# A change to a kernel

A Trainium2 kernel in Tile. Each change is traced through the code before it is run; then its result is given, and at the end why.

## The inputs

From the reference program:

~~~python
D_MODEL = 1024
BATCH = 1
SEQ = 1024
DEPTH = 1
D_PLE = 256
CONV_WIDTH = 4
NORM_EPS = 1e-6
RG_WIDTH = D_MODEL // 2
RG_BLOCKS = 8
RG_BLOCK = RG_WIDTH // RG_BLOCKS
RG_C = 8.0
GDN_HEADS = 8
GDN_DK = 128
GDN_DV = 128
GDN_KEY = GDN_HEADS * GDN_DK
GDN_VAL = GDN_HEADS * GDN_DV
GDN_CHUNK = 64
S5_WIDTH = D_MODEL // 2
S5_GROUP = 16
S5_GROUPS = S5_WIDTH // S5_GROUP
S5_STATE = 64
D_MIX = RG_WIDTH + GDN_VAL + S5_WIDTH
N_IN = 2 * RG_WIDTH + 2 * GDN_KEY + 2 * GDN_VAL + 2 * GDN_HEADS + 2 * S5_WIDTH
kernel_name = 'hymba_style_rglru_gdn_s5_hybrid'
_first_inputs = setup_inputs
_narrow_inputs = setup_inputs
~~~

The reference program's inputs, by name, type and shape:

~~~text
x: float32 [1, 1024, 1024]
p: float32 [1, 1, 1024, 256]
norm_g: float32 [1, 1024]
w_in: float32 [1, 1024, 6160]
rg_conv_w: float32 [1, 4, 512]
rg_conv_b: float32 [1, 512]
rg_w_a: float32 [1, 8, 64, 64]
rg_b_a: float32 [1, 512]
rg_w_x: float32 [1, 8, 64, 64]
rg_b_x: float32 [1, 512]
rg_lambda: float32 [1, 512]
gdn_conv_w: float32 [1, 4, 3072]
gdn_a_log: float32 [1, 8]
gdn_dt_bias: float32 [1, 8]
gdn_norm_g: float32 [1, 128]
s5_a_re: float32 [1, 32, 64]
s5_a_im: float32 [1, 32, 64]
s5_b_re: float32 [1, 32, 64, 16]
s5_b_im: float32 [1, 32, 64, 16]
s5_c_re: float32 [1, 32, 16, 64]
s5_c_im: float32 [1, 32, 16, 64]
s5_d: float32 [1, 512]
s5_log_dt: float32 [1, 32]
s5_w_glu: float32 [1, 512, 512]
s5_b_glu: float32 [1, 512]
w_out: float32 [1, 2048, 1024]
ple_norm_g: float32 [1, 1024]
ple_w_gate: float32 [1, 1024, 1024]
ple_w_proj: float32 [1, 256, 1024]
final_norm_g: float32 [1024]
~~~

## The kernel

This version passes the check below. Parts that the changes do not touch are left out, as marked.

~~~python
import math
from bisect import insort
from contextlib import ExitStack
from inspect import isgenerator
import numpy as np
import concourse.bacc as bacc
import concourse.bass as bass
import concourse.tile as tile
from concourse import bass_utils, mybir
F32 = mybir.dt.float32
F32R = mybir.dt.float32r
AF = mybir.ActivationFunctionType
ALU = mybir.AluOpType
PSUM = bass.MemoryType.PSUM
# ... lines 15 to 18 left out
P = 128
S = 1024
D = 1024
KB = D // P
NT = S // P
# ... lines 24 to 26 left out
SHARED = (3, 7)
SOLVE_G = 8
# ... lines 29 to 33 left out
        self.gen, self.lane, self.room, self.ready, self.prio, self.after, self.done = gen, lane, room, ready, prio, after, False
        self.name = gen.__name__
class Trunk:
# ... lines 37 to 40 left out
    PRIO = dict(squares=2, colsum=2, scale=2, split=2, drain=-1, save=-0.5, conv=1, gates=2, blocks=2, part_g=1, s5_out=1, shift=-1, k_post=1, q_post=1, v_post=-0.5, chain=1, chain_out=-1, finish=1, solve=1, levels=1, glu_prep=0.5, pre=1, glu_post=2, split_late=1, split_soon=-0.5, add=-0.5, ple_norm=2, s5_base=0.5, s5_tables=2, decay=2, decay_late=-1, wstream=-1, mstream=0.5)
    def __init__(self, tc, ins, out):
# ... lines 43 to 49 left out
        self.hleft, self.hdone, self.drains, self.cybusy, self.rawbusy = [KB, KB], set(), [], [], []
# ... lines 51 to 98 left out
    def account(self):
        code = self.nc.cur_bb.bb.instructions
        last = 0.0
        for ins in code[self.seen:]:
# ... lines 103 to 112 left out
            for w, t, r in acc:
                m = self.mem.get(t.name)
                if m is None:
                    m = self.mem[t.name] = {}
                    if hasattr(t, "tag"):
# ... lines 118 to 121 left out
                        old.append(t.name)
# ... lines 123 to 169 left out
    def fill(self, **kw):
# ... lines 171 to 174 left out
    def ps(self, pool, shape, reads=1):
        t = pool.tile(shape, F32, name=self.names[pool])
        self.open[t.name] = [pool, reads]
        return t
    def room(self, pool, n=1):
        return sum(p is pool for p, _ in self.open.values()) + n <= self.bufs[pool]
    def spawn(self, gen, lane, after=(), room=None, prio=None):
        t = Task(gen, lane, room, self.account(), self.PRIO.get(gen.__name__, 0) if prio is None else prio, tuple(after))
        self.tasks.append(t)
        self.tasks.sort(key=lambda z: z.prio)
        return t
    def step(self, t):
# ... lines 187 to 190 left out
        t.after = ()
        try:
            y = next(t.gen)
            if isinstance(y, tuple):
                t.lane, t.room = y
            else:
                t.lane, t.room = y or t.lane, None
        except StopIteration:
            t.done = True
# ... lines 200 to 202 left out
    def when(self, t):
        if not all(a.done for a in t.after):
            return None
        if t.room is not None and not (t.room() if callable(t.room) else self.room(t.room)):
            return None
        ready = max([t.ready] + [a.ready for a in t.after])
        e = {"v": DVE, "a": ACT, "g": POOL}.get(t.lane)
        return ready if e is None else max(ready, self.free.get(e, 0.0) - self.AHEAD[math.ceil(t.prio) + 1])
    def tick(self):
        self.account()
        side, go = 1, True
        while go:
            go = False
            for t in list(self.tasks):
                if t.lane == "pe" and not side:
                    continue
                w = self.when(t)
                if w is not None and w <= self.now:
                    side -= t.lane == "pe"
# ... lines 222 to 224 left out
    def wait(self, cond):
        while not cond():
            self.tick()
            if not cond():
                self.free[PE] = max(self.now, min(z for z in map(self.when, self.tasks) if z is not None))
    def need(self, *tasks):
        self.wait(lambda: all(t.done for t in tasks))
    def slot(self, tag, shape, name, dtype=F32):
        return self.wk.tile(shape, dtype, name=name, tag=tag, bufs=SLOTS[tag])
    def consts(self, pool):
# ... lines 235 to 237 left out
        nc.gpsimd.affine_select(out=c, in_=c, compare_op=ALU.not_equal, fill=1.0, base=0,
# ... lines 239 to 244 left out
        nc.gpsimd.affine_select(out=c, in_=self.ones, compare_op=ALU.is_ge, fill=0.0, base=0,
                                pattern=[[1, P]], channel_multiplier=-1)
        self.upper = c
    def load(self, pool, name, shape, src=None):
        t = pool.tile(shape, F32, name="c_" + name)
        self.nc.sync.dma_start(out=t, in_=self.i[name] if src is None else src)
# ... lines 251 to 273 left out
    def rstd_of(self, pool, ss, scale, eps, n, tag, bufs=2):
        x = pool.tile([P, n], F32, name=tag, bufs=bufs)
        self.nc.vector.tensor_scalar(out=x, in0=ss, scalar1=scale, scalar2=eps, op0=ALU.mult, op1=ALU.add)
        yield "v"
        return (yield from self.rsqrt(pool, x, n, tag, bufs))
# ... lines 279 to 282 left out
    def transpose_split(self, src, hi, lo, pool):
        nc = self.nc
        for q in range(2):
# ... lines 286 to 290 left out
            nc.scalar.copy(out=hi[:, ts], in_=pt)
            yield "v"
            nc.vector.tensor_tensor(out=lo[:, ts], in0=pt, in1=hi[:, ts].bitcast(F32), op=ALU.subtract)
    def norm_x(self, hpool, sp, startup, key):
# ... lines 295 to 298 left out
        H = [slice(0, 512), slice(512, 1024)]
        xt = [self.slot(tag, [P, S], "xt") for tag in ("dec", "dec", "AT", "AT", "raw", "raw", "qT", "qT")]
        there = {}
        for half in range(2):
# ... lines 303 to 314 left out
        def squares(half, box, sums):
            box.append(self.ps(self.psg, [P, 4, KB]))
            for k in range(KB):
# ... lines 318 to 320 left out
                sums.append(self.spawn(colsum(z, box[0], k), "pe", sums[-1:]))
# ... lines 322 to 325 left out
        def scale(half, box, sums):
            yield "v", lambda: len(sums) == KB and all(t.done for t in sums)
# ... lines 328 to 336 left out
            yield "pe", self.psg
            rb = self.ps(self.psg, [P, 512], KB)
            for t in range(4):
                self.mm(out=rb[:, t * P:(t + 1) * P], lhsT=r[:, t:t + 1].to_broadcast([P, P]), rhs=self.ident, start=True, stop=True)
            for k in range(KB):
                self.spawn(split(half, k, rb), "v")
        def split(half, k, rb):
            x, hi, lo = (z[:, H[half]] for z in (xt[k], self.hhi[:, k], self.hlo[:, k]))
# ... lines 345 to 351 stand in the diff
            self.hleft[half] -= 1
        for half in range(2):
            box, sums = [], []
            self.spawn(squares(half, box, sums), "a", room=lambda half=half: there[half, 0] <= self.now and self.room(self.psg))
            self.spawn(scale(half, box, sums), "v", room=lambda sums=sums: len(sums) == KB)
    def weight(self, key):
        nc = self.nc
        src, kb = (self.i["s5_w_glu"][key[1]], 4) if isinstance(key, tuple) else (self.i["w_blk"][key], KB)
        raw = self.wp.tile([P, kb, P], F32, name="wraw", bufs=1)
        nc.sync.dma_start(out=raw, in_=src)
        yield "a"
# ... lines 363 to 370 stand in the diff
    def take(self, key):
        self.need(self.wtask[key])
        if key in self.follow:
            self.fetch(self.follow[key])
        return self.wts.pop(key)
    def drain(self, ps, evac, half):
        r = evac(ps, half, slice(512 * half, 512 * half + 512))
        if isgenerator(r):
            yield from r
    def psum(self):
        self.need(*self.drains[-2:-1])
        return self.psp.tile([P, 512], F32, name="pp")
    def project(self, blk, evac, room=None, then=None):
        whi, wlo = self.take(blk)
        for half in range(2):
            sl = slice(512 * half, 512 * half + 512)
            ps = self.psum()
            n = 0
            for k in range(KB):
                self.wait(lambda: (half, k) in self.hdone)
                for w, h in ((whi, self.hhi), (whi, self.hlo), (wlo, self.hhi)):
                    self.fill(out=ps, lhsT=w[:, k, :], rhs=h[:, k, sl], start=(n == 0), stop=(n == 3 * KB - 1))
                    n += 1
            self.drains.append(self.spawn(self.drain(ps, evac, half), "a", self.drains[-1:], room))
            if then:
                then(half)
    def project_conv(self, blk, wconv, bias, act=None, after=()):
        nc = self.nc
        self.wait(lambda: all(z() for z in self.rawbusy[-2:-1]))
        raw = self.slot("raw", [P, 3 + S], "raw")
        self.rawbusy.append(lambda: all(t.done for t in out))
        y = self.slot("cy", [P, S], "cy")
# ... lines 403 to 408 stand in the diff
                yield
            if act:
                yield "a", lambda: all(t.done for t in after)
                yield from act(y, raw, sl)
        def evac(ps, half, sl):
# ... lines 414 to 426 stand in the diff
        nc = self.nc
        v = nc.vector
        raw = pool.tile([P, KB, 16], F32, name="baraw")
        nc.sync.dma_start(out=raw, in_=self.i["w_ba"])
# ... lines 431 to 436 left out
        nc.scalar.copy(out=wa[:, :, 0:16], in_=raw)
        nc.scalar.copy(out=wb[:, :, 0:16], in_=raw)
        nc.scalar.mul(out=wb[:, :, 16:32], in_=self.ones.rearrange("p (k c) -> p k c", k=KB), mul=0.0)
        yield "v"
        v.tensor_tensor(out=wa[:, :, 16:32], in0=raw, in1=wa[:, :, 0:16].bitcast(F32), op=ALU.subtract)
        bT = self.slot("kT", [32, S], "baT")
        for half in range(2):
            sl = slice(512 * half, 512 * half + 512)
            yield "pe", lambda: not self.hleft[half] and self.room(self.psa)
            ps = self.ps(self.psa, [32, 512])
# ... lines 447 to 454 left out
        ps = self.ps(self.psc, [P, NT, 32])
# ... lines 456 to 462 left out
        NZ = 68
        z = pool.tile([P, NZ], F32, name="spz")
        zh = z[:, :64].rearrange("p (h t) -> p h t", h=8)
        v.tensor_tensor(out=zh, in0=ba[:, :, 8:16].rearrange("p t h -> p h t"),
                        in1=dtb.unsqueeze(2).to_broadcast([P, 8, NT]), op=ALU.add)
        v.tensor_scalar(out=z[:, 64:68], in0=lam, scalar1=-1.0, scalar2=None, op0=ALU.mult)
        na = pool.tile([P, NZ], F32, name="spna")
        v.scalar_tensor_tensor(out=na, in0=z, scalar=-1.0, in1=z, op0=ALU.mult, op1=ALU.min)
        yield "a"
        e = pool.tile([P, NZ], F32, name="spe")
        nc.scalar.activation(out=e, in_=na, func=AF.Exp)
        ea = pool.tile([P, 8], F32, name="ea")
        nc.scalar.activation(out=ea, in_=alog, func=AF.Exp)
# ... lines 476 to 482 stand in the diff
        v.tensor_tensor(out=s, in0=e, in1=d, op=ALU.mult)
        s2 = pool.tile([P, NZ], F32, name="sps2")
        v.tensor_tensor(out=s2, in0=s, in1=s, op=ALU.mult)
        q = pool.tile([P, NZ], F32, name="spq")
# ... lines 487 to 493 left out
        sp = pool.tile([P, NZ], F32, name="sp")
        v.scalar_tensor_tensor(out=sp, in0=q, scalar=2.0, in1=z, op0=ALU.mult, op1=ALU.add)
        g = pool.tile([P, 8, NT], F32, name="gg")
        v.scalar_tensor_tensor(out=g, in0=sp[:, :64].rearrange("p (h t) -> p h t", h=8), scalar=-1.0,
                               in1=ea.unsqueeze(2).to_broadcast([P, 8, NT]), op0=ALU.mult, op1=ALU.mult)
        self.rsc = keep.tile([P, 4], F32, name="rsc")
        self.rsc2 = keep.tile([P, 4], F32, name="rsc2")
        v.tensor_scalar(out=self.rsc, in0=sp[:, 64:68], scalar1=4.0, scalar2=None, op0=ALU.mult)
        v.tensor_scalar(out=self.rsc2, in0=sp[:, 64:68], scalar1=-8.0, scalar2=None, op0=ALU.mult)
        self.beta = keep.tile([P, 64], F32, name="beta")
        v.tensor_scalar(out=self.beta.rearrange("p (h t) -> p h t", h=8), in0=th.rearrange("p t h -> p h t"),
                        scalar1=0.5, scalar2=0.5, op0=ALU.mult, op1=ALU.add)
        gf = g.rearrange("p h t -> p (h t)")
        yield "pe", self.psc
        ps = self.ps(self.psc, [P, 2, 64], 3)
# ... lines 509 to 515 stand in the diff
        yield "a"
        self.egl = keep.tile([P, 64], F32, name="egl")
        nc.scalar.activation(out=self.egl, in_=ps[:, 1, :], func=AF.Exp)
        self.ekd = keep.tile([P, 64], F32, name="ekd")
        nc.scalar.activation(out=self.ekd, in_=df, func=AF.Exp)
        self.egc = keep.tile([P, 64], F32, name="egc")
        nc.scalar.activation(out=self.egc, in_=gc, func=AF.Exp)
        yield "pe", self.psc
        pt = self.ps(self.psc, [64, P])
        self.tr(out=pt, in_=gc, identity=self.ident)
        yield "v"
        self.negc = keep.tile([P, 64], F32, name="negc")
        v.tensor_scalar(out=self.negc, in0=self.egc, scalar1=-1.0, scalar2=None, op0=ALU.mult)
        gr = pool.tile([64, P], F32, name="gr")
        v.tensor_copy(out=gr, in_=pt)
# ... lines 531 to 555 stand in the diff
            self.rw = self.slot("XT", [P, 2, 4, P], "rw")
            nc.gpsimd.memset(self.rw, 0.0)
            yield "d"
            for n, nm in enumerate(("rg_w_a", "rg_w_x")):
                for b in range(2):
# ... lines 561 to 563 left out
    def rg_tile(self, i, after):
        xr, raw, cv = self.project_conv(i, self.rcw[:, i, :], self.rcb[:, i:i + 1])
        box = []
        t = self.spawn(self.rg_post(i, xr, box), "pe", after=cv + after, room=self.psa)
        self.cybusy = [t]
        return t, box
    def rg_gate(self, i, box):
        sg = self.slot("sz", [P, S], "rsg")
        self.project(4 + i, lambda ps, half, sl: self.nc.scalar.activation(out=sg[:, sl], in_=ps, func=AF.Silu))
        box.extend((self.drains[-1], sg))
    def rg_post(self, i, xr, box):
# ... lines 575 to 577 left out
        H = [slice(0, 512), slice(512, 1024)]
        for w in range(2):
            ps = []
            for half in range(2):
                yield "pe", self.psa
                ps.append(self.ps(self.psa, [P, 512]))
                self.mm(out=ps[half], lhsT=self.rw[:, w, i, :], rhs=xr[:, H[half]], start=True, stop=True)
            for half in range(2):
                yield "a"
                nc.scalar.activation(out=(r, gi)[w][:, H[half]], in_=ps[half], func=AF.Sigmoid,
                                     bias=(self.rba, self.rbx)[w][:, i:i + 1])
        yield "a"
        T = self.slot("sz", [P, S], "rT")
        nc.scalar.activation(out=T, in_=r, func=AF.Tanh, scale=self.rsc[:, i:i + 1])
        yield "v"
        nc.vector.tensor_tensor(out=gi, in0=gi, in1=xr, op=ALU.mult)
        yield "a"
        nc.scalar.activation(out=r, in_=r, func=AF.Exp, scale=self.rsc2[:, i:i + 1])
# ... lines 596 to 607 stand in the diff
        nc.vector.tensor_tensor(out=T, in0=T, in1=gi, op=ALU.mult)
        yield
        nc.vector.tensor_tensor_scan(out=r, data0=om, data1=T, initial=0.0, op0=ALU.mult, op1=ALU.add)
        yield "v", lambda: box and box[0].done
        sg = box[1]
# ... lines 613 to 615 left out
    def exp_acc(self, T, x):
        nc = self.nc
        v = nc.vector
        xx = T("x")
        v.tensor_scalar(out=xx, in0=x, scalar1=-87.0, scalar2=None, op0=ALU.max)
        k = T("k")
# ... lines 622 to 625 left out
        th = T("t")
        yield "a"
        nc.scalar.activation(out=th, in_=xx, func=AF.Tanh, scale=0.5)
# ... lines 629 to 631 left out
        q = T("q")
        v.scalar_tensor_tensor(out=q, in0=th, scalar=2.0, in1=xx, op0=ALU.mult, op1=ALU.mult)
        e2 = T("e").bitcast(mybir.dt.int32)
        v.tensor_scalar(out=e2, in0=k, scalar1=127.0, scalar2=8388608.0, op0=ALU.add, op1=ALU.mult)
        e2 = e2.bitcast(F32)
        ex = T("ex")
        v.scalar_tensor_tensor(out=ex, in0=q, scalar=1.0, in1=e2, op0=ALU.add, op1=ALU.mult)
        return ex, q, e2
    def cmul(self, eng, outr, outi, ar, ai, br, bi, t1, t2):
# ... lines 641 to 644 left out
        tt(out=outr, in0=outr, in1=t1, op=ALU.subtract)
        tt(out=outi, in0=ar, in1=bi, op=m)
        tt(out=outi, in0=outi, in1=t2, op=ALU.add)
    def s5_base(self, keep, pool):
# ... lines 649 to 657 left out
        T = lambda n: small[:, next(free), :]
        wide = pool.tile([P, 32, 28], F32, name="s_w", bufs=1)
        yield "v"
        dt, _, _ = yield from self.exp_acc(T, ldt)
        yield
        ar, b = T("s_ar"), T("s_b")
        v.tensor_tensor(out=ar, in0=are, in1=dt, op=m)
        v.tensor_tensor(out=b, in0=aim, in1=dt, op=m)
        er, q, e2 = yield from self.exp_acc(T, ar)
        yield
        em = T("s_em")
        v.tensor_tensor(out=em, in0=q, in1=e2, op=m)
        v.scalar_tensor_tensor(out=em, in0=e2, scalar=-1.0, in1=em, op0=ALU.add, op1=ALU.add)
        k = T("s_k")
# ... lines 672 to 677 left out
        sn, shf = T("s_sn"), T("s_sh")
        yield "a", lambda: not self.hleft[GATE]
        nc.scalar.activation(out=sn, in_=b, func=AF.Sin)
        nc.scalar.activation(out=shf, in_=b, func=AF.Sin, scale=0.5)
        yield "v"
        v.tensor_tensor(out=shf, in0=shf, in1=shf, op=m)
        cs = T("s_cs")
        v.tensor_scalar(out=cs, in0=shf, scalar1=-2.0, scalar2=1.0, op0=m, op1=ALU.add)
        yield
        re, im, t1, t2 = T("s_re"), T("s_im"), T("s_t1"), T("s_t2")
# ... lines 688 to 690 left out
        den = T("s_den")
# ... lines 692 to 699 left out
        kr = keep.tile(sh, F32, name="s_kr")
        ki = keep.tile(sh, F32, name="s_ki")
# ... lines 702 to 704 left out
        v.tensor_tensor(out=t1, in0=t1, in1=t2, op=ALU.subtract)
# ... lines 706 to 714 left out
        for n in (1, 2, 4):
            bc = lambda a: a[:, :, n:n + 1].to_broadcast([P, 32, n])
# ... lines 717 to 719 left out
        K = lambda n, w: keep.tile(sh + [w], F32, name=n)
        Aq, Bq, Ag, Bg = K("s_Aq", 8), K("s_Bq", 8), K("s_Ag", 9), K("s_Bg", 9)
# ... lines 722 to 732 left out
        cpy(Ag[H0], pr[H0])
        ng(Ag[H1], pi[H1])
        ng(Bg[H0], pi[H0])
        ng(Bg[H1], pr[H1])
        self.s5p = (Aq, Bq, Ag, Bg)
        c8, s8 = keep.tile(sh, F32, name="s_c8"), keep.tile(sh, F32, name="s_s8")
        R8 = keep.tile(sh, F32, name="s_R8")
# ... lines 740 to 742 left out
        for _ in range(3):
# ... lines 744 to 746 left out
            v.tensor_tensor(out=c8, in0=c8, in1=t1, op=ALU.subtract)
# ... lines 748 to 751 left out
    def s5_tables(self, i, pool, tabs):
# ... lines 753 to 760 left out
        bre, bim, cre, cim, br, bi, G0 = (w[:, z] for z in range(7))
# ... lines 762 to 764 left out
        G = self.slot("kT", [P, 8, 8, 16], "s_G")
        kr, ki = (a[:, gs].unsqueeze(2).to_broadcast(sh) for a in self.s5k)
        Aq, Bq, Ag, Bg = (a[:, gs, :] for a in self.s5p)
        def outer(o, tt, a, x, b, y, n, eng):
            s4 = [P, 8, n, 16]
            xa = lambda z: z.unsqueeze(2).to_broadcast(s4)
            aa = lambda z: z.unsqueeze(3).to_broadcast(s4)
            eng.tensor_tensor(out=o, in0=xa(x), in1=aa(a), op=m)
            yield
            eng.tensor_tensor(out=tt, in0=xa(y), in1=aa(b), op=m)
            yield
            eng.tensor_tensor(out=o, in0=o, in1=tt, op=ALU.add)
# ... lines 777 to 789 stand in the diff
        Qf = Q.rearrange("p g j c -> p g (j c)")
        Gf = G.rearrange("p g l o -> p g (l o)")
        for q in range(2):
            pool_ = (self.psc, self.pso)[q]
# ... lines 794 to 807 left out
        while n < P:
            bc = lambda a: a[:, :, n - 1:n].to_broadcast([P, 8, n])
# ... lines 810 to 813 left out
        for q in range(2):
            pool_ = (self.psc, self.pso)[q]
            yield "pe", lambda: part.done and part.ready <= self.now and self.room(pool_)
            pt = self.ps(pool_, [16, 4, P])
            for k in range(4):
                gg = 4 * q + k
                self.mm(out=pt[:, k, 0:16], lhsT=Qf[:, gg, 112:128], rhs=G0[:, gg, :], start=True, stop=True)
# ... lines 821 to 827 left out
    def s5_in(self, i, tables, tabs, box, outs):
        sh = [P, 8, P]
        uP = self.slot("vn", sh, "s_uP")
        self.project(40 + i, lambda ps, half, sl: self.nc.scalar.copy(
            out=uP[:, :, 64 * half:64 * half + 64], in_=ps.rearrange("p (c j) -> p j c", j=8)))
        t = self.spawn(self.s5_post(i, uP, tabs), "d", tables + self.drains[-1:])
        outs.append(self.spawn(self.s5_out(i, uP, box), "d", outs[-1:] + [t], lambda: len(box) > 0))
        return t
    def s5_gate(self, i):
        nc = self.nc
        self.wait(lambda: all(z() for z in self.rawbusy[-2:-1]))
        sg = self.slot("raw", [P, 8, P], "s_sg")
        self.project(44 + i, lambda ps, half, sl: nc.scalar.activation(
# ... lines 841 to 844 left out
        sv = self.spawn(save_sg(), "d", self.drains[-1:])
        self.rawbusy.append(lambda: sv.done)
    def s5_post(self, i, uP, tabs):
# ... lines 848 to 859 left out
        def shift():
# ... lines 861 to 864 left out
                if j == 3:
                    yield
            self.shifted.add(i)
        shifted = self.spawn(shift(), "g")
        V = self.slot("on", sh, "s_V")
# ... lines 870 to 877 stand in the diff
            yield "a"
            nc.scalar.copy(out=V[:, G4[q], :], in_=pt)
            yield "v"
            v.tensor_tensor(out=t1[:, G4[q], :], in0=pt, in1=C[:, G4[q], :], op=m)
# ... lines 882 to 890 left out
        for gg in range(8):
            v.tensor_tensor_scan(out=Z[:, gg, :], data0=R8[:, gg:gg + 1].to_broadcast([P, P]), data1=t1[:, gg, :],
# ... lines 893 to 901 left out
        v.tensor_tensor(out=X[:, :, 1:], in0=Z[:, :, :P - 1], in1=C[:, :, :P - 1], op=m)
        yield
        v.tensor_tensor(out=Zs, in0=Zs, in1=Sn, op=m)
        yield
# ... lines 906 to 913 stand in the diff
                self.mm(out=pt[:, k, :], lhsT=Gf[:, gg, :], rhs=X[:, gg, :], start=False, stop=True)
            yield "a"
            nc.scalar.copy(out=Y[:, G4[q], :], in_=pt)
        yield "d"
# ... lines 918 to 931 left out
    def gdn_setup(self, cp):
        self.gcw = self.load(cp, "gdn_conv_w", [P, 24, 4])
        self.gng = self.load(cp, "gdn_norm_g", [P, 1])
# ... lines 935 to 945 left out
    def k_proj(self, h):
        nc, d = self.nc, self.hd[h]
        kT = d["kT"] = self.slot("kT", [P, S], "kT")
        def act(y, raw, sl):
            nc.scalar.activation(out=kT[:, sl], in_=y[:, sl], func=AF.Silu)
            yield
        y, raw, cv = self.project_conv(16 + h, self.gcw[:, 8 + h, :], None, act, self.posts[:3] if h < 2 else self.posts)
        d["k"] = self.spawn(self.k_post(h, cv), "d", after=cv[:1] + [self.decays[h]] + ([self.hd[h - 3]["levels"]] if h >= 3 else []))
    def sums(self, src, cv):
        nc = self.nc
        ss = self.tiny.tile([P, NT], F32, name="ss", bufs=2)
        for q in range(2):
            yield "pe", lambda: cv[q].done and cv[q].ready <= self.now and self.room(self.psg)
            pt = self.ps(self.psg, [P, 4, P], 4)
# ... lines 960 to 969 left out
    def k_post(self, h, cv):
# ... lines 971 to 973 left out
        dec = yield from self.load_dec(h)
        ss = self.tiny.tile([P, NT], F32, name="kss", bufs=2)
        AT = d["AT"] = self.slot("AT", [P, NT, P], "AT")
        yield "pe", lambda: cv[1].done and cv[1].ready <= self.now and self.room(self.psg, 2)
        pts = [self.ps(self.psg, [P, 4, P], 8) for _ in range(2)]
        for q, pt in enumerate(pts):
# ... lines 980 to 990 left out
        r = yield from self.rsqrt(self.tiny, ss, NT, "kr")
# ... lines 992 to 996 left out
        for q, pt in enumerate(pts):
# ... lines 998 to 1009 left out
    def solve(self, h0):
# ... lines 1011 to 1016 left out
        nc.gpsimd.affine_select(out=W, in_=W, compare_op=ALU.not_equal, fill=1.0, base=0,
                                pattern=[[1, 32], [-1, 32]], channel_multiplier=0)
        tmp = self.gp.tile([64, 256], F32, name="sT", bufs=1)
        e, lane = (nc.gpsimd, "g") if h0 >= SOLVE_G else (nc.vector, "v")
        yield lane
        for j in range(31):
            n, m = j + 1, 31 - j
            tv = tmp[:, :n * m].rearrange("p (c i) -> p c i", c=n)
            e.tensor_tensor(out=tv, in0=W[:, :n, j:j + 1].to_broadcast([64, n, m]),
                                    in1=A[:, j:j + 1, j + 1:].to_broadcast([64, n, m]), op=ALU.mult)
            yield
            e.tensor_tensor(out=W[:, :n, j + 1:], in0=W[:, :n, j + 1:], in1=tv, op=ALU.subtract)
# ... lines 1029 to 1031 left out
    def q_proj(self, h):
        nc, d = self.nc, self.hd[h]
        qT = d["qT"] = self.slot("qT", [P, S], "qT")
        def act(y, raw, sl):
            nc.scalar.activation(out=qT[:, sl], in_=y[:, sl], func=AF.Silu)
            yield
        y, raw, cv = self.project_conv(8 + h, self.gcw[:, h, :], None, act)
        d["q"] = self.spawn(self.q_post(h, cv), "d", after=cv[:1] + [d["k"]])
    def q_post(self, h, cv):
        nc, d = self.nc, self.hd[h]
        dec = yield from self.load_dec(h)
        ps = yield from self.sums(d["qT"], cv)
# ... lines 1044 to 1046 left out
        for q in range(2):
            yield "pe", self.psg
            pt = self.ps(self.psg, [P, 4, P])
# ... lines 1050 to 1053 left out
    def v_proj(self, h):
        nc, d = self.nc, self.hd[h]
        def act(y, raw, sl):
            nc.scalar.activation(out=y[:, sl], in_=y[:, sl], func=AF.Silu)
            yield
        y, raw, cv = self.project_conv(24 + h, self.gcw[:, 16 + h, :], None, act)
        d["v"] = self.spawn(self.v_post(h, y), "pe", after=cv + [d["k"]], room=self.psg)
        self.cybusy = [d["v"]]
    def v_post(self, h, y):
        nc, d = self.nc, self.hd[h]
        vn = d["vn"] = self.slot("vn", [P, NT, P], "vn")
        for q in range(2):
            pt = self.ps(self.psg, [P, 4, P])
# ... lines 1067 to 1069 left out
            nc.vector.tensor_tensor(out=vn[:, ts, :], in0=pt, in1=d["sk"][:, ts].unsqueeze(2).to_broadcast([P, 4, P]),
                                    op=ALU.mult)
            if q == 0:
                yield "pe", self.psg
    def z_proj(self, h):
        nc, d = self.nc, self.hd[h]
        sz = d["sz"] = self.slot("sz", [P, S], "sz")
        self.project(32 + h, lambda ps, half, sl: nc.scalar.activation(out=sz[:, sl], in_=ps, func=AF.Silu))
        d["z"] = self.drains[-1]
    def levels(self, h):
# ... lines 1080 to 1095 left out
        yield "pe", self.psa
        ps = self.ps(self.psa, [P, NT, 32], 2)
# ... lines 1098 to 1105 left out
        yield "pe", self.psa
        ps = self.ps(self.psa, [P, NT, 32], 3)
# ... lines 1108 to 1116 left out
        yield "pe", self.psa
        ps = self.ps(self.psa, [P, NT, 64])
# ... lines 1119 to 1123 left out
        yield "pe", self.psa
        ps = self.ps(self.psa, [P, NT, 64])
# ... lines 1126 to 1129 left out
    def chain(self, h):
# ... lines 1131 to 1136 left out
        for t in range(NT):
# ... lines 1138 to 1146 left out
            if t < NT - 1:
                pk = self.ps(self.psa, [P, P])
                self.tr(out=pk, in_=kT[:, sl], identity=self.ident)
            if t:
# ... lines 1151 to 1155 left out
                a.activation(out=oi, in_=po[:, 1, :], func=AF.Copy, scale=self.egc[:, hc:hc + 1])
            if t < NT - 1:
                kd = gp.tile([P, P], F32, name="kd", bufs=2)
                a.activation(out=kd, in_=pk, func=AF.Copy, scale=self.ekd[:, hc:hc + 1])
# ... lines 1160 to 1179 left out
            yield "pe", lambda: self.room(self.psc) and self.room(self.pso) and self.room(self.psa)
# ... lines 1181 to 1191 left out
    def finish(self, h):
# ... lines 1193 to 1198 left out
        r = yield from self.rsqrt(gp, r, NT, "or")
        szv = sz.rearrange("p (t i) -> p t i", t=NT)
        for q in range(2):
            yield "v"
            ts = slice(4 * q, 4 * q + 4)
            v.tensor_tensor(out=on[:, ts, :], in0=on[:, ts, :], in1=r[:, ts].unsqueeze(2).to_broadcast([P, 4, P]),
                            op=ALU.mult)
            yield "pe", self.psa
            pt = self.ps(self.psa, [P, 4, P])
# ... lines 1208 to 1213 left out
    def gdn(self, zs):
        hd = self.hd
        for h in range(HEADS):
            d = hd[h]
            prev = [hd[h - 1]["chain"]] if h else []
            d["chain"] = self.spawn(self.chain(h), "pe", [d["levels"], d["q"], d["v"]] + prev,
                                    lambda: self.room(self.psc) and self.room(self.pso) and self.room(self.psa))
# ... lines 1221 to 1237 left out
    def mm3(self, ps, pairs):
        n, last = 0, 3 * len(pairs) - 1
        for (ah, al), (bh, bl) in pairs:
            for l, r in ((ah, bh), (ah, bl), (al, bh)):
                self.fill(out=ps, lhsT=l, rhs=r, start=(n == 0), stop=(n == last))
                n += 1
    def glu_prep(self, zs):
        nc = self.nc
        for k, (ta, tb) in enumerate((("kT", "kT"), ("sA", "sW"), ("vn", "XT"), ("qT", "AQ"))):
            yield "d", lambda: self.decs < SLOTS["dec"] and (self.hd[7]["solve"], self.hd[6]["chain"])[k > 1].done
# ... lines 1248 to 1251 left out
            hi, lo = self.slot(ta, [P, S], "gzh", F32R), self.slot(tb, [P, S], "gzl", F32R)
            nc.scalar.copy(out=hi, in_=z)
            yield "v"
            nc.vector.tensor_tensor(out=lo, in0=z, in1=hi.bitcast(F32), op=ALU.subtract)
            self.decs -= 1
            zs.append((hi, lo))
    def glu(self, zs, bg):
        nc = self.nc
        def pre(i, box):
# ... lines 1261 to 1266 left out
            box.append(g)
# ... lines 1268 to 1272 left out
        for i in range(4):
# ... lines 1274 to 1280 left out
            for half in range(2):
# ... lines 1282 to 1284 left out
                self.drains.append(self.spawn(self.drain(ps, lambda ps, half, sl, i=i, sig=sig: nc.scalar.activation(
                    out=sig[:, :, 4 * half:4 * half + 4].rearrange("p c j -> p j c"),
                    in_=ps.rearrange("p (j c) -> p j c", c=P), func=AF.Sigmoid, bias=bg[:, i:i + 1]), half), "a", self.drains[-1:]))
            t.append(self.spawn(glu_post(i, sig, box), "v", self.drains[-1:] + [pr]))
        return t
    def ple_proj(self):
        nc = self.nc
        self.ppd = self.dram.tile([S, D], F32, name="ppd")
        H = [slice(0, 512), slice(512, 1024)]
# ... lines 1294 to 1297 left out
            for k in range(2):
                raws[n, k] = self.slot("kT", [P, S], "praw")
                a, b = next(tags)
                hl[n, k] = self.slot(a, [P, S], "ph", F32R), self.slot(b, [P, S], "pl", F32R)
# ... lines 1302 to 1308 stand in the diff
        for half, n in ((0, 0), (0, 1), (1, 1), (1, 0)):
            for k in range(2):
                nc.sync.dma_start(out=raws[n, k][:, H[half]], in_=self.i[src[n]][k * P:(k + 1) * P, H[half]])
                parts[half, n, k] = self.spawn(part(half, n, k), "a")
# ... lines 1313 to 1321 left out
        n, banks = 0, (self.psp, self.psa, self.psc, self.psp, self.psa, self.pso)
        for g, nh in ((0, 0), (0, 1), (1, 0), (1, 1)):
            self.need(*(parts[z, m, k] for k in range(2) for z, m in ((g, 0), (nh, 1))))
            for t in range(4 * g, 4 * g + 4):
                tl = slice(t * P, (t + 1) * P)
                if t % 2 == 0:
                    self.need(*self.drains[-3:-2])
                    o = self.slot("AQ", [P, 2, 512], "po")
                pool = banks[n % len(banks)]
                self.need(*self.drains[-len(banks):1 - len(banks)])
                if pool is self.psp:
                    ps = self.psp.tile([P, 512], F32, name="pp")
                else:
                    self.wait(lambda: self.room(pool))
# ... lines 1336 to 1338 left out
                self.drains.append(self.spawn(save(ps, t, nh, o), "a", self.drains[-1:]))
                n += 1
    def wstream(self):
        nc = self.nc
        items = [("o", nh, k) for nh in range(2) for k in self.korder] + [("g", n2, k) for n2 in range(2) for k in range(KB)]
        for n, key in enumerate(items):
            yield "d", lambda: self.wused + 16 > n and n < len(self.ws) + 2
            w = self.i["w_out" if key[0] == "o" else "ple_w_gate"]
            raw = self.slot("raw", [P, 512], "wsr")
            nc.sync.dma_start(out=raw, in_=w[key[2] * P:(key[2] + 1) * P, 512 * key[1]:512 * key[1] + 512])
            hl = self.fr.tile([P, 2, 512], F32R, name="ws", bufs=16)
            self.spawn(self.split_late(raw, hl, key, self.ws, nc.gpsimd), "a")
    def split_late(self, raw, hl, key, store, e):
        nc = self.nc
        nc.scalar.copy(out=hl[:, 0, :], in_=raw)
        yield "v" if e is nc.vector else "g"
        e.tensor_tensor(out=hl[:, 1, :], in0=raw, in1=hl[:, 0, :].bitcast(F32), op=ALU.subtract)
        store[key] = hl
    def mstream(self):
        nc = self.nc
        n = 0
        for nh in range(2):
            for g in range(2):
                for k in self.korder:
                    yield "d", lambda: self.mused + 3 > n and n < len(self.ms) + 2 and (k != 4 + HEADS - 1 or self.hd[HEADS - 1]["fin"].done)
                    raw = self.slot("dec", [P, 512], "mr")
                    nc.sync.dma_start(out=raw, in_=self.mix[k, :, 512 * g:512 * g + 512])
                    m = self.slot("AT", [P, 2, 512], "mhl", F32R)
                    self.spawn(self.split_late(raw, m, (nh, g, k), self.ms, nc.vector), "a", prio=self.PRIO["split_soon"])
# ... lines 1368 to 1371 left out
    def out_proj(self):
        nc = self.nc
        self.h = [self.slot(t, [P, D], "h") for t in ("qT", "qT", "AQ", "AQ", "vn", "vn", "XT", "XT")]
        sets = [[(self.psp, "pp")] * 2 + [(self.psg, "pg")] * 2,
                [(self.psa, "pg")] * 2 + [(self.psc, "pc"), (self.pso, "po")]]
# ... lines 1377 to 1388 left out
        for nh in range(2):
            sl = slice(512 * nh, 512 * nh + 512)
            for g in range(2):
# ... lines 1392 to 1395 left out
                for ki, k in enumerate(self.korder):
                    w = self.until(self.ws, ("o", nh, k))
                    m = self.until(self.ms, (nh, g, k))
                    for t in range(4):
                        tl = slice(t * P, (t + 1) * P)
                        for z, (a, b) in enumerate(((0, 0), (0, 1), (1, 0))):
                            self.fill(out=ps[t], lhsT=m[:, a, tl], rhs=w[:, b, :], start=(ki == 0 and z == 0),
# ... lines 1403 to 1405 left out
                for t in range(4):
                    adds.append(self.spawn(add(4 * g + t, sl, ps[t], nh), "d", adds[-1:]))
# ... lines 1408 to 1411 left out
    def ple_norm(self, t):
# ... lines 1413 to 1418 left out
        r = yield from self.rstd_of(sp, ss, 1.0 / D, EPS, 1, "fr")
        yield
        nc.vector.scalar_tensor_tensor(out=hs, in0=ht, scalar=r, in1=self.plg, op0=ALU.mult, op1=ALU.mult)
    def ple_transpose(self, t):
# ... lines 1423 to 1425 left out
        yield from self.transpose_split(self.hs[t], th, tlo, self.psg)
# ... lines 1427 to 1437 left out
    def ple(self, sp):
        nc = self.nc
        def fetch(t, box):
            pp = self.slot("dec", [P, D], "fpp")
            nc.sync.dma_start(out=pp, in_=self.ppd[t * P:(t + 1) * P, :])
            box.append(pp)
            yield
        def gated(t, gt, box, sl):
            e, lane = (nc.vector, "v") if t == NT - 1 else (nc.gpsimd, "g")
            yield lane
# ... lines 1448 to 1456 left out
        def post(t, ss2, box):
# ... lines 1458 to 1460 left out
            r2 = yield from self.rstd_of(sp, r2, 1.0 / D, EPS, 1, "fr2")
# ... lines 1462 to 1464 left out
            else:
                nc.vector.tensor_scalar(out=ht[:, :512], in0=box[0][:, :512], scalar1=r2[:, 0:1], scalar2=None, op0=ALU.mult)
                nc.scalar.activation(out=ht[:, 512:], in_=box[0][:, 512:], func=AF.Copy, scale=r2[:, 0:1])
# ... lines 1468 to 1471 left out
        for t in range(NT):
# ... lines 1473 to 1482 left out
            for n2 in range(2):
# ... lines 1484 to 1487 left out
                self.drains.append(self.spawn(self.drain(ps, lambda ps, half, sl, gt=gt: nc.scalar.activation(
                    out=gt[:, sl], in_=ps, func=AF.Sigmoid), n2), "a", self.drains[-1:]))
                parts.append(self.spawn(gated(t, gt, (box, ss2), sl), "d", [f] + self.drains[-1:]))
            posts.append(self.spawn(post(t, ss2, box), "v", parts))
# ... lines 1492 to 1494 left out
    def build(self):
        tc, nc = self.tc, self.nc
        with ExitStack() as st:
            E = st.enter_context
# ... lines 1499 to 1501 left out
            cp = E(tc.tile_pool(name="const", bufs=1))
            self.tiny = cp
            self.wk = E(tc.tile_pool(name="wk", bufs=1))
            self.consts(cp)
            self.psp = E(tc.tile_pool(name="psp", bufs=2, space=PSUM))
            self.psg = E(tc.tile_pool(name="psg", bufs=2, space=PSUM))
            self.psa = E(tc.tile_pool(name="psa", bufs=2, space=PSUM))
# ... lines 1509 to 1511 left out
            self.wp = E(tc.tile_pool(name="wp", bufs=2, side="right"))
            hp = hst.enter_context(tc.tile_pool(name="hn", bufs=1, side="right"))
            self.names = {self.psp: "pp", self.psg: "pg", self.psa: "pg", self.psc: "pc", self.pso: "po"}
            self.bufs = {self.psp: 2, self.psg: 2, self.psa: 2, self.psc: 1, self.pso: 1}
# ... lines 1516 to 1525 left out
            with ExitStack() as s5s:
                s5k = s5s.enter_context(tc.tile_pool(name="s5k", bufs=1))
                p1 = s5s.enter_context(tc.tile_pool(name="p1s", bufs=1))
                sbs = ExitStack()
                sb = sbs.enter_context(tc.tile_pool(name="s0", bufs=1))
                base = self.spawn(self.s5_base(s5k, p1), "d")
# ... lines 1532 to 1543 left out
                for kind, i in ORDER:
# ... lines 1545 to 1555 left out
                    else:
                        self.need(*last)
                        self.rg_gate(i, gate)
                        if i == 0:
                            self.need(g, base)
                            sbs.close()
                            box.append(s5s.enter_context(tc.tile_pool(name="s5y", bufs=1)))
# ... lines 1563 to 1571 left out
            with tc.tile_pool(name="gdn", bufs=1) as self.gp:
# ... lines 1573 to 1639 left out
~~~

## The check

Each version is built for the chip and then run in the instruction-level simulator with its race detector on. The run must end, and the outputs must be finite and agree with the reference within bounds. A version can fail by a data race, a semaphore race, a deadlock, NaN or inf, wrong values, a read of memory that it has not written, or a refusal by the build. The simulator fills memory that was never written with NaN and refuses most reads of bytes that still belong to an earlier tile. Tile gives a tile its slot at its first write; tiles of one tag take their slots in the order in which the code first writes them, while other ready work may be reordered; a deadlock over slots is found when the kernel is built.

## Change 1, to the kernel above

~~~diff
--- before.py
+++ after.py
@@ -345,7 +345,7 @@
             nc.vector.scalar_tensor_tensor(out=x, in0=x, scalar=g[:, k:k + 1], in1=rb, op0=ALU.mult, op1=ALU.mult)
             yield "a"
             nc.scalar.copy(out=hi, in_=x)
-            e, lane = (nc.gpsimd, "g") if k in SHARED else (nc.vector, "v")
+            e, lane = nc.vector, "v"
             yield lane
             e.tensor_tensor(out=lo, in0=x, in1=hi.bitcast(F32), op=ALU.subtract)
             self.hdone.add((half, k))
@@ -363,8 +363,8 @@
         hi = self.wp.tile([P, kb, P], F32R, name="whi")
         lo = self.wp.tile([P, kb, P], F32R, name="wlo")
         nc.scalar.copy(out=hi, in_=raw)
-        yield "g"
-        nc.gpsimd.tensor_tensor(out=lo, in0=raw, in1=hi.bitcast(F32), op=ALU.subtract)
+        yield "v"
+        nc.vector.tensor_tensor(out=lo, in0=raw, in1=hi.bitcast(F32), op=ALU.subtract)
         self.wts[key] = hi, lo
     def fetch(self, key):
         self.wtask[key] = self.spawn(self.weight(key), "d")
@@ -403,6 +403,10 @@
         busy, out = self.cybusy, []
         def conv(half):
             sl = slice(512 * half, 512 * half + 512)
+            yield "a", lambda: all(t.done for t in busy)
+            nc.scalar.activation(out=y[:, sl], in_=raw[:, 3 + sl.start:3 + sl.stop], func=AF.Identity, scale=wconv[:, 3:4],
+                                 bias=0.0 if bias is None else bias)
+            yield "v"
             for j in (2, 1, 0):
                 nc.vector.scalar_tensor_tensor(out=y[:, sl], in0=raw[:, j + sl.start:j + sl.stop], scalar=wconv[:, j:j + 1],
                                                in1=y[:, sl], op0=ALU.mult, op1=ALU.add)
@@ -414,13 +418,8 @@
             if half == 0:
                 nc.gpsimd.memset(raw[:, :3], 0.0)
             nc.scalar.copy(out=raw[:, 3 + 512 * half:3 + 512 * half + 512], in_=ps)
-            yield
-            if bias is None:
-                nc.scalar.activation(out=y[:, sl], in_=ps, func=AF.Identity, scale=wconv[:, 3:4])
-            else:
-                nc.scalar.activation(out=y[:, sl], in_=ps, func=AF.Identity, scale=wconv[:, 3:4], bias=bias)
-        self.project(blk, evac, lambda: not self.hleft[1] and all(t.done for t in busy),
-                     lambda half: out.append(self.spawn(conv(half), "v", self.drains[-1:])))
+        self.project(blk, evac, lambda: not self.hleft[1],
+                     lambda half: out.append(self.spawn(conv(half), "d", self.drains[-1:])))
         self.cybusy = list(out)
         return y, raw, out
     def gates(self, pool, keep):
@@ -476,7 +475,7 @@
         th = pool.tile([P, NT, 8], F32, name="bth")
         nc.scalar.activation(out=th, in_=ba[:, :, 0:8], func=AF.Tanh, scale=0.5)
         yield "v"
-        d = pool.tile([P, NZ], F32, name="spd")
+        d = na
         v.tensor_scalar(out=d, in0=e, scalar1=2.0, scalar2=None, op0=ALU.add)
         v.reciprocal(out=d, in_=d)
         s = pool.tile([P, NZ], F32, name="sps")
@@ -509,7 +508,7 @@
         self.mm(out=ps[:, 0, :], lhsT=self.upper, rhs=gf, start=True, stop=True)
         self.mm(out=ps[:, 1, :], lhsT=self.ones, rhs=gf, start=True, stop=True)
         yield "v"
-        gc = keep.tile([P, 64], F32, name="gc")
+        gc = pool.tile([P, 64], F32, name="gc")
         v.tensor_copy(out=gc, in_=ps[:, 0, :])
         df = pool.tile([P, 64], F32, name="gdf")
         v.tensor_tensor(out=df, in0=ps[:, 1, :], in1=gc, op=ALU.subtract)
@@ -531,25 +530,29 @@
         yield "d"
         self.grow = self.dram.tile([HEADS, S], F32, name="grow")
         nc.sync.dma_start(out=self.grow.rearrange("h (t i) -> (h t) i", t=NT), in_=gr)
-        self.gc = gc
+        self.ngc = keep.tile([P, 64], F32, name="ngc")
+        nc.vector.tensor_scalar(out=self.ngc, in0=gc, scalar1=-1.0, scalar2=None, op0=ALU.mult)
     def decay(self, h):
         nc = self.nc
         gb = self.slot("sz", [P, NT, P], "gcb")
         nc.sync.dma_start(out=gb.rearrange("p t i -> p (t i)"), in_=self.grow[h].partition_broadcast(P))
         yield "g"
-        nc.gpsimd.tensor_tensor(out=gb, in0=gb, in1=self.gc[:, h * NT:(h + 1) * NT].unsqueeze(2).to_broadcast([P, NT, P]),
-                                op=ALU.subtract)
-        yield
-        nc.gpsimd.affine_select(out=gb, in_=gb, compare_op=ALU.is_ge, fill=-1e4, base=0,
+        nc.gpsimd.affine_select(out=gb, in_=gb, compare_op=ALU.is_ge, fill=-1e30, base=0,
                                 pattern=[[0, NT], [1, P]], channel_multiplier=-1)
         yield "a"
-        nc.scalar.activation(out=gb, in_=gb, func=AF.Exp)
+        for t in range(NT):
+            c = h * NT + t
+            nc.scalar.activation(out=gb[:, t, :], in_=gb[:, t, :], func=AF.Exp, bias=self.ngc[:, c:c + 1])
+            if t == 3:
+                yield
         yield "d"
         nc.sync.dma_start(out=self.dec[h], in_=gb.rearrange("p t i -> p (t i)"))
     def rg_setup(self, cp):
         nc = self.nc
         self.rcw = self.load(cp, "rg_conv_w", [P, 4, 4])
         self.rcb = self.load(cp, "rg_conv_b", [P, 4])
+        self.least = cp.tile([P, 1], F32, name="least")
+        nc.gpsimd.memset(self.least, 1e-30)
         self.rba = self.load(cp, "rg_b_a", [P, 4])
         self.rbx = self.load(cp, "rg_b_x", [P, 4])
         def blocks():
@@ -596,12 +599,10 @@
         yield "v"
         om = xr
         nc.vector.scalar_tensor_tensor(out=om, in0=r, scalar=1.0, in1=T, op0=ALU.add, op1=ALU.mult)
-        yield "v"
-        nc.vector.tensor_scalar(out=T, in0=T, scalar1=1e-30, scalar2=None, op0=ALU.max)
-        yield "g"
-        nc.gpsimd.tensor_scalar(out=om, in0=om, scalar1=-1.0, scalar2=1.0, op0=ALU.mult, op1=ALU.add)
         yield "a"
-        nc.scalar.activation(out=T, in_=T, func=AF.Sqrt)
+        nc.scalar.activation(out=T, in_=T, func=AF.Sqrt, bias=self.least)
+        yield
+        nc.scalar.activation(out=om, in_=om, func=AF.Identity, scale=-1.0, bias=1.0)
         yield "v"
         nc.vector.scalar_tensor_tensor(out=T, in0=r, scalar=1.0, in1=T, op0=ALU.add, op1=ALU.mult)
         yield
@@ -777,13 +778,13 @@
             yield
         def part_g():
             u = self.slot("AT", [P, 8, 8, 16], "s_tmg")
-            yield from outer(G, u, Ag[:, :, 1:9], cre, Bg[:, :, 1:9], cim, 8, g)
-            yield from outer(G0.unsqueeze(2), u[:, :, 0:1, :], Ag[:, :, 0:1], cre, Bg[:, :, 0:1], cim, 1, g)
+            yield from outer(G, u, Ag[:, :, 1:9], cre, Bg[:, :, 1:9], cim, 8, v)
+            yield from outer(G0.unsqueeze(2), u[:, :, 0:1, :], Ag[:, :, 0:1], cre, Bg[:, :, 0:1], cim, 1, v)
         self.cmul(v, br, bi, bre, bim, kr, ki, t[:, :, 0, :], t[:, :, 1, :])
         yield
         q = outer(Q, t, Aq, br, Bq, bi, 8, v)
         next(q)
-        part = self.spawn(part_g(), "g", room=lambda: i == 0 or i - 1 in self.shifted)
+        part = self.spawn(part_g(), "v", room=lambda: i == 0 or i - 1 in self.shifted)
         yield
         yield from q
         QT = self.slot("kT", [P, 8, P], "s_QT")
@@ -870,8 +871,8 @@
         t1 = self.slot("sA", sh, "s_V1")
         G4 = [slice(0, 4), slice(4, 8)]
         for q in range(2):
-            yield "pe", self.psg
-            pt = self.ps(self.psg, [P, 4, P], 2)
+            yield "pe", lambda: self.room(self.psg) or self.room(self.psa)
+            pt = self.ps(self.psg if self.room(self.psg) else self.psa, [P, 4, P], 2)
             for k in range(4):
                 gg = 4 * q + k
                 self.mm(out=pt[:, k, :], lhsT=QT[:, gg, :], rhs=U[:, gg, :], start=True, stop=True)
@@ -906,8 +907,8 @@
         v.tensor_tensor(out=X[:, :, 1:], in0=X[:, :, 1:], in1=Zs[:, :, :P - 1], op=ALU.subtract)
         Y = self.slot("sW", sh, "s_Y")
         for q in range(2):
-            yield "pe", lambda: shifted.done and self.room(self.psg)
-            pt = self.ps(self.psg, [P, 4, P])
+            yield "pe", lambda: shifted.done and (self.room(self.psg) or self.room(self.psa))
+            pt = self.ps(self.psg if self.room(self.psg) else self.psa, [P, 4, P])
             for k in range(4):
                 gg = 4 * q + k
                 self.mm(out=pt[:, k, :], lhsT=MT[:, gg, :], rhs=U[:, gg, :], start=True, stop=False)
@@ -1302,7 +1303,7 @@
         def part(half, n, k):
             r, (hi, lo) = raws[n, k][:, H[half]], (z[:, H[half]] for z in hl[n, k])
             nc.scalar.copy(out=hi, in_=r)
-            e, lane = (nc.gpsimd, "g") if half else (nc.vector, "v")
+            e, lane = nc.vector, "v"
             yield lane
             e.tensor_tensor(out=lo, in0=r, in1=hi.bitcast(F32), op=ALU.subtract)
         parts = {}
~~~

### Trace

1. Hunks in order.
 - `split` (norm_x): the `lo` subtraction goes to VectorE for every k. It touches `hhi`, `hlo` and `xt`.
 - `weight`: the `wlo` subtraction goes from GpSimd to VectorE.
 - `project_conv`: the tap-3 activation moves from `evac` (reading PSUM) into `conv` (reading `raw`). The wait on `busy` moves with it, so the first write of `y` (tag "cy") moves too.
 - `gates`: `d = na`; `gc` moves from `keep` to `pool`; `self.gc` becomes `self.ngc`.
 - `decay`: the GpSimd subtraction becomes an Exp bias, and the fill becomes -1e30.
 - `rg_setup`/`rg_post`: new `least` tile; the clamp becomes a Sqrt bias; `1-om` moves to ScalarE.
 - `s5_tables`: `part_g` runs on VectorE.
 - `s5_post`: its two PSUM allocations may use `psg` or `psa`.
 - `ple_proj.part`: always VectorE.

2. `split`, `weight`, `part`. Operands are SBUF tiles with 128 partitions starting at partition 0, so both inputs start in one quadrant, and VectorE does the same subtraction. In `weight`, could the VectorE write of `wlo` wait on matmuls not yet emitted? `take` does `self.need(self.wtask[key])`, then fetches `follow[key]`. Pool `wp` has two buffers. If `follow` names the next block, the fetch for n+1 at take(n) reuses the slot of n-1, whose matmuls were emitted by the preceding `project`. The order of `follow` is left out but not changed. `self.wts[key] = hi, lo` still follows the write.

3. `project_conv`, data. `evac` writes `raw[:, :3]` by memset and `raw[:, 3+512*half : 3+512*half+512]` by copy.
 - Half 0 now reads `raw[:, 3:515]` for tap 3, and `raw[:, 2:514]`, `raw[:, 1:513]`, `raw[:, 0:512]` for j = 2, 1, 0. All lie in 0..514, which the half-0 drain wrote.
 - Half 1 reads 515:1027 down to 512:1024. This needs 512..514 from half 0; drains are chained through `self.drains[-1:]`, so both are emitted before conv(1).
 - `then(half)` runs after the append, so `conv` waits on its own half's drain.
 The value is the same: `raw` is a float32 copy of `ps` (the slot's default dtype is F32). Scale is a [P,1] pointer; bias is `rcb[:, i:i+1]` or 0.0.

4. `project_conv`, slot of `y`. Could the new `y` be written while the old one still has readers? `busy` is taken from `self.cybusy` before it is replaced. Both halves wait `all(t.done for t in busy)` before the activation. The old users are the convs (k and q, whose `act` reads y inside `conv`), or `d["v"]`, or rg_post's `t`. Thus even a single cy slot is reused only after the last access is emitted.

5. `project_conv`, slot of `raw`. The activation is a new reader of `raw`, but it sits inside `conv`, and `rawbusy` holds `all(t.done for t in out)`. Before tile n the list has n entries, so `[-2:-1]` is tile n-2. With two slots the reader is covered; the SLOTS table is left out. `out` has both halves by the time `project` returns. `not self.hleft[1]` remains, which protects the `xt` tiles on tag "raw".

6. `project_conv`, what the removed wait also held. Drains form one chain, so a later non-conv block's drain used to come behind `busy`. Now it may come earlier.
 - z_proj: for v_proj(h), the rawbusy wait is on the block two earlier. If the head order is k, q, v, z, that is k(h)'s convs, which wait on v_post(h-1), so `sz(h)` still follows v_post(h-1).
 - rg_gate(i): it writes `rsg` on "sz". Previously its drain came after rg_post(i-1). Now it could precede `rT` of i-1 unless something else orders them. The loop has `self.need(*last)` directly before `self.rg_gate(i, gate)`. What `last` holds, and the slot count of "sz", are left out. The printed lines show a guard at the right place but not its content, so this remains a residual risk.
 - Progress: `conv` waits only for earlier blocks' tasks, drains no longer hold `psp` for `busy`, and `wait` keeps ticking tasks. No cycle appears among the printed lines.

7. `gates`. `na` is read by `nc.scalar.activation(out=e, in_=na, func=AF.Exp)` before `d` is written from `e`; Tile orders that write after the read. The printed later lines read only e, d, s, q and z; lines 487 to 493 are left out. `gc` is used by `df`, `egc`, the transpose and `ngc`, all inside `gates`; the printed close `sbs.close()` follows `self.need(g, base)`, so `ngc` is emitted first if `g` is the gates task. `ngc` is in `keep`, as `gc` was: 256 bytes exchanged for 256. The temporary pool gains 256 and loses 272; `least` adds 4 bytes before padding. The growth is small and no total can be formed. No printed line still uses `self.gc`.

8. `decay`. For partition j and column i, `gb` holds gc_i of chunk t. The select keeps i - j >= 0 and fills the rest with -1e30. Exp then receives gb + ngc[:, h*8+t]. Columns of gc are (h t), since `gf` is "p (h t)"; h=0,t=0 gives column 0, h=3,t=4 gives 28, h=7,t=7 gives 63, so bounds hold. Does the mask still give 0? -1e30 is finite in float32, and adding -gc leaves it hugely negative, so Exp saturates at 0. Kept entries equal gc_i - gc_j, as before. The first write is still the DMA, and the store follows all eight activations. `ngc` is set at the end of `gates`, where `self.gc` was set.

9. `rg_post`. T = tanh(rsc·r) with rsc = 4·softplus and r a sigmoid, so T >= 0. sqrt(T + 1e-30) matches sqrt(max(T, 1e-30)) to rounding, and sqrt never sees a negative input. `om` reads T before Sqrt overwrites it, and Tile tracks that. `least` is memset in `rg_setup` in pool `cp`, named identically at the read. `Identity, scale=-1.0, bias=1.0` yields 1 - om; the Trainium skill gives ACTIVATE as func(scale*in + bias) with immediates or per-partition pointers. Identity is among the filler functions of each table set, so it does not clash with Sqrt.

10. `part_g`. Only the engine and lane change. Operands are [P,8,n,16], the shape that `outer(Q, ..., v)` already gives this engine. The n=1 call writes `G0.unsqueeze(2)` with `u[:, :, 0:1, :]`, shapes [P,8,1,16]. Is `v` bound? `self.cmul(v, ...)` in the same function uses it. The `shifted` condition is kept, and readers still wait on `part.done`.

11. `s5_post` PSUM. The lambda needs room in either pool; `step` follows `when` at once, so the conditional chooses a pool with room. [P,4,P] float32 is 2048 bytes, one bank, legal in `psa` (finish uses the same shape). Could it deadlock with rg_post, which holds one psa tile while asking for another? The s5 holder then waits only for lanes "a" and "v"; its reads (2, or 1 for Y) free it through `open`, with no second PSUM request while it holds one. The inner k loop starts and finishes its matmuls without a yield, so the accumulation groups of Y, start=True then start=False, are not interleaved with another pool's bank.

12. Weighing. Data, masks, bounds and engine legality close. The riskiest new access is the late first write of `y` and the late read of `raw`. They close on `yield "a", lambda: all(t.done for t in busy)` and on `rawbusy`. The open point is the earlier "sz" write by rg_gate, for which `self.need(*last)` stands as a partly unseen guard; if it failed, the result would be a slot deadlock at build. The forecast is a pass.

Verdict before the run: it passes the check (chance of passing: 71 in 100).

### Result

The version passed the check.

## Why change 1 passed

A near version produced NaN or inf:

~~~text
NonfiniteError: dt.float32@gcb_2513_set:[[1024, 128], [1, 128]]_acted has 6447 nonfinite elements, 39.349365234375%
~~~

From that version to this one:

~~~diff
--- before.py
+++ after.py
@@ -537,13 +537,13 @@
         gb = self.slot("sz", [P, NT, P], "gcb")
         nc.sync.dma_start(out=gb.rearrange("p t i -> p (t i)"), in_=self.grow[h].partition_broadcast(P))
+        yield "g"
+        nc.gpsimd.affine_select(out=gb, in_=gb, compare_op=ALU.is_ge, fill=-1e30, base=0,
+                                pattern=[[0, NT], [1, P]], channel_multiplier=-1)
         yield "a"
         for t in range(NT):
             c = h * NT + t
             nc.scalar.activation(out=gb[:, t, :], in_=gb[:, t, :], func=AF.Exp, bias=self.ngc[:, c:c + 1])
-            if t % 4 == 3:
+            if t == 3:
                 yield
-        yield "g"
-        nc.gpsimd.affine_select(out=gb, in_=gb, compare_op=ALU.is_ge, fill=0.0, base=0,
-                                pattern=[[0, NT], [1, P]], channel_multiplier=-1)
         yield "d"
         nc.sync.dma_start(out=self.dec[h], in_=gb.rearrange("p t i -> p (t i)"))
~~~

The most fragile place is `decay`. The passing kernel subtracted `self.gc`, filled with -1e4, then took Exp. The change folds the subtraction into Exp's bias, so the select must still come first. It does: `affine_select` with `fill=-1e30` stands before `func=AF.Exp, bias=self.ngc[:, c:c + 1]`.

On partition j, column i, kept entries have i >= j. Since `g` is minus a softplus times an exponential, `gc` falls along the chunk. Kept exponents gc_i - gc_j are therefore at most about 0, while those with i < j are positive and may be large. Filled entries have a hugely negative argument, and Exp gives 0.

The near version ran Exp over the whole tile and selected with `fill=0.0` afterwards. Its message names `gcb` after `_acted`, with 6447 nonfinite elements. At 39.349365234375% that is of 16384 = 128 × 128, one `gb[:, t, :]`. The side with i < j holds 8128, so 6447 fits overflow of most of it; no indices are given, but the repair replaces only that side before Exp, and it passed.

The deciding rule comes from the message: a nonfinite activation output is reported at the write, even where a later select would replace it. Whether the near version's final result would be right on a chip is not run.

The trace in hindsight. Step 8 decided it: it placed the select before Exp and asked whether -1e30 still gives 0. It did not name the overflow that this order prevents, and step 12 ranked `y` and `raw` as riskiest.

Step 6, "`conv` waits only for earlier blocks' tasks", is false: it also waits for its own half's drain through `self.drains[-1:]`, and `act` waits for `after`.

Step 7, "read only e, d, s, q and z", is false: later printed lines also read `sp`, `ea`, `th` and others, though none reads the old contents of `na`, whose tile `d` now names.

Step 9, "to rounding", is false where T is near 1e-30: at T = 1e-30 the two roots differ by a factor of sqrt(2), a difference of about 4e-16.

The pass settles, in the simulator, step 6's doubt about `rsg`, step 5's `raw` slots and step 7's lines 487 to 493. Steps 2, 5, 6 and 7 rested partly on left-out lines.

To carry over. When a subtraction is folded into an Exp bias on a masked tile, check that the mask is applied before Exp, with a fill that stays finite and drives Exp to 0, because this check reports inf at the activation even if a later select would remove it.
